# A change to a kernel

A Trainium2 kernel in raw Bass. Each change is traced through the code before it is run; then its result is given, and at the end why.

## The inputs

From the reference program:

~~~python
D_MODEL = 1024
BATCH = 1
SEQ = 1024
DEPTH = 2
GRID_W = 64
CTX_LEN = 256
N_HEADS = 8
N_KV_HEADS = 2
HEAD_DIM = 64
GROUP = N_HEADS // N_KV_HEADS
ATTN_W = N_HEADS * HEAD_DIM
KV_W = N_KV_HEADS * HEAD_DIM
SHORT_W = 512
SHORT_K = 3
CONF_W = 512
CONF_K = 31
N_BRANCH = 3
Q_BLOCK = 128
ROPE_THETA = 10000.0
RMS_EPS = 1e-6
LN_EPS = 1e-5
SPLIT_SIZES = (ATTN_W, KV_W, KV_W, ATTN_W,
               SHORT_W, SHORT_W, SHORT_W, SHORT_W,
               CONF_W, CONF_W, CONF_W,
               N_BRANCH * D_MODEL)
D_IN = sum(SPLIT_SIZES)
K_LO = ATTN_W
V_HI = ATTN_W + 2 * KV_W
kernel_name = "hybrid_gqa_shortconv_conformer_dit_block"
_drawn_inputs = setup_inputs
def setup_inputs(seed: int = 0) -> dict:
    key = jax.random.key(seed)
    ks = jax.random.split(key, 24)
    f32 = jnp.float32
    beta = (8.0 * DEPTH) ** -0.25
    def nrm(k, shape, scale):
        return jax.random.normal(k, shape, f32) * scale
    return {
        "x": nrm(ks[0], (BATCH, SEQ, D_MODEL), 1.0),
        "c": nrm(ks[1], (BATCH, D_MODEL), 1.0),
        "ctx": nrm(ks[2], (BATCH, CTX_LEN, D_MODEL), 1.0),
        "c_ctx": nrm(ks[3], (D_MODEL,), 1.0),
        "w_mod": nrm(ks[4], (DEPTH, D_MODEL, 3 * D_MODEL), D_MODEL ** -0.5),
        "b_mod": nrm(ks[5], (DEPTH, 3 * D_MODEL), 0.02),
        "w_in": nrm(ks[6], (DEPTH, D_MODEL, D_IN), D_MODEL ** -0.5),
        "q_gain": 1.0 + nrm(ks[7], (DEPTH, HEAD_DIM), 0.02),
        "k_gain": 1.0 + nrm(ks[8], (DEPTH, HEAD_DIM), 0.02),
        "w_proj_attn": nrm(ks[9], (DEPTH, ATTN_W, D_MODEL), beta * ATTN_W ** -0.5),
        "w_short_conv": nrm(ks[10], (DEPTH, SHORT_K, SHORT_W), SHORT_K ** -0.5),
        "w_proj_short": nrm(ks[11], (DEPTH, SHORT_W, D_MODEL), beta * SHORT_W ** -0.5),
        "w_conf_dw": nrm(ks[12], (DEPTH, CONF_K, CONF_W), CONF_K ** -0.5),
        "b_conf_dw": nrm(ks[13], (DEPTH, CONF_W), 0.02),
        "conf_ln_g": 1.0 + nrm(ks[14], (DEPTH, CONF_W), 0.02),
        "conf_ln_b": nrm(ks[15], (DEPTH, CONF_W), 0.02),
        "w_proj_conf": nrm(ks[16], (DEPTH, CONF_W, D_MODEL), beta * CONF_W ** -0.5),
        "b_proj_conf": nrm(ks[17], (DEPTH, D_MODEL), 0.02),
        "w_out": nrm(ks[18], (DEPTH, D_MODEL, D_MODEL), beta * D_MODEL ** -0.5),
        "post_ln_g": 1.0 + nrm(ks[19], (DEPTH, D_MODEL), 0.02),
        "post_ln_b": nrm(ks[20], (DEPTH, D_MODEL), 0.02),
    }
def setup_inputs(seed=0):
    import zlib
    import numpy as np
    out = dict(_drawn_inputs(seed))
    spreads = {}
    factors = {'ctx': 8.0,
     'c_ctx': 6.027,
     'b_mod': 6.147,
     'q_gain': 8.0,
     'k_gain': 8.0,
     'b_conf_dw': 8.0,
     'conf_ln_g': 58.661,
     'conf_ln_b': 53.441,
     'b_proj_conf': 35.364}
    for name, (base, spread) in spreads.items():
        noise = np.random.default_rng([zlib.crc32(name.encode()), seed]).standard_normal(out[name].shape)
        drawn = base * np.exp(spread * noise) if base else spread * noise
        out[name] = __import__('jax').numpy.asarray(drawn.astype(out[name].dtype))
    for name, factor in factors.items():
        out[name] = (out[name] * factor).astype(out[name].dtype)
    return out
~~~

## The kernel

This version passes the check below. Parts that the changes do not touch are left out, as marked.

~~~python
from contextlib import ExitStack
import numpy as np
import concourse.bass as bass
from concourse import mybir
F32 = mybir.dt.float32
F32R = mybir.dt.float32r
ACT = mybir.ActivationFunctionType
ALU = mybir.AluOpType
AX_X = mybir.AxisListType.X
P = 128
D = 1024
KD = D // P
LAT, CTX = 1024, 256
TALL = LAT + CTX
NTOK = TALL // P
DEPTH = 2
GRID_W = 64
HD = 64
NKV = 2
W3 = 512
KW = W3 // P
SHORT_K, CONF_K = 3, 31
SPAD, CPAD = SHORT_K // 2, CONF_K // 2
ALPHA = (2.0 * DEPTH) ** 0.25
# ... lines 25 to 28 left out
TL = [TALL] + [LAT] * (DEPTH - 1)
# ... lines 30 to 41 left out
I_QKV, I_G, I_ZA, I_CONF, I_SHORT, I_ZC, I_M, I_OUT, NJ = 0, 6, 30, 34, 42, 58, 62, 86, 102
N_PRE = 8
J0 = [0, NJ + N_PRE]
GRP = 512
V_PG, V_PB, V_BPC, V_CG, V_CB, V_BDW = 0, 8, 16, 24, 28, 32
# ... lines 47 to 49 left out
NV = V_BM + 3 * KD
# ... lines 51 to 53 left out
O_OMEAN, O_OVAR = (9, 11), (10, 12)
SLOT = (0, 1536)
TB = (3072, 3584)
FB = (0, 512)
PT0 = (1024, 3072)
S0 = 1536
O0 = 3584
TAPS = [t for t in range(CONF_K) if t != CPAD]
N_TAP = KW * len(TAPS)
TAPS_CONF, TAPS_SH, TAPS_SB = 12, 8, 10
def chunks(n):
    return [(c, min(512, n - c)) for c in range(0, n, 512)]
def segs(T):
    return [(0, LAT, 0)] + ([(LAT, CTX, 1)] if T > LAT else [])
def op_width(l, op):
# ... lines 69 to 74 stand in the diff
            c0, w = group(l, g)
            return [(c0 + c, m) for c, m in chunks(w)]
    return chunks(op_width(l, op))
def pieces(l, op):
    n = sum(len(op_cols(a, b)) for a in range(DEPTH) for b in range(N_OPS) if (a, b) < (l, op))
    return [(n + i, c, m) for i, (c, m) in enumerate(op_cols(l, op))]
def last_piece(l, op):
    return pieces(l, op)[-1][0]
def qkv_width(l, i):
    return TALL if i in (0, 5) else TL[l]
def wide(i):
    return W3 if I_M <= i < I_OUT else D
def tile_of(n):
    l = 0 if n < NJ else 1
    return l, n - J0[l]
def is_kept(n):
    l, i = tile_of(n)
    return l == DEPTH - 1 and i >= I_OUT + KD
# ... lines 93 to 129 left out
def steps_of(l):
    return [(un, kt) for un, u in enumerate(att_units(l)) for kt in range(u[3])]
# ... lines 132 to 135 left out
def pt_table():
# ... lines 137 to 140 left out
    for l in range(DEPTH):
# ... lines 142 to 153 left out
def fill_table(l):
    points = [(("a", i), n) for i, n in enumerate((32, 32, 12, 20))] + [(("p", i), 24) for i in range(4)]
# ... lines 156 to 159 left out
    out, at, used, want = {}, 0, 0, 0
    for key, n in points:
        want += 512 * n
        first = at
# ... lines 164 to 166 left out
        out[key] = (first, at)
    out["e", 1] = (at, len(cols))
    return out
FILL = [fill_table(l) for l in range(DEPTH)]
# ... lines 171 to 183 left out
def build(nc, hT_in, cvec, wmod, w8, w4, vecs, gains, rope, ident_in, outT):
    with ExitStack() as ctx:
        def sem(name):
            return ctx.enter_context(nc.semaphore(name))
# ... lines 188 to 228 left out
        Z = [at("Z0", [P, KD, GRP], F32, rX), at("Z1", [P, KD, TALL - GRP], F32, rX + KD * GRP * 4)]
# ... lines 230 to 261 left out
        ones = small("ones", [P, P])
        vec = small("vec", [P, DEPTH, NV])
# ... lines 264 to 272 left out
        eps = small("eps", [P, 1])
# ... lines 274 to 276 left out
        PS = ctx.enter_context(nc.psum_tensor("PS", [P, 4096], F32))
        hT1 = nc.dram_tensor("hT1", [KD, P, TALL], F32, kind="Internal").ap()
# ... lines 279 to 281 left out
        def tbank(f, n):
            return PS[:, TB[f % 2]:TB[f % 2] + n]
# ... lines 284 to 306 left out
        t_done = sem("piece_done")
        t_free = [sem(f"piece_read{i}") for i in range(2)]
        s_rawfree = sem("raw_free")
        s_mean = sem("ln_mean")
# ... lines 311 to 355 left out
        s_lacc = sem("ln_square_added")
        s_csum = sem("ln_sum")
        s_dev = sem("ln_deviation")
        s_lsq = sem("ln_square")
        s_std = sem("ln_std")
        s_norm = sem("ln_normalised")
        s_hact = sem("conf_activated")
        s_z = sem("z_ready")
        s_hn = sem("h_normalised")
        s_hst = sem("h_stored")
        s_outst = sem("out_stored")
# ... lines 367 to 372 left out
        def wait_slot(eng, n):
            eng.wait_ge(sfree[n % 2], jobs_of(n))
        @block.sync
        def _(sp):
            def load(n):
# ... lines 378 to 381 left out
                elif i < 0:
                    src = w8[l, I_G + N_G + i]
                else:
                    src = w8[l, i if i < I_M else N_WIN + (i - I_OUT) % KD]
                if n >= 2:
                    sp.wait_ge(wsplit[n % 2], n // 2 * 2)
                sp.dma_start(wraw[n % 2][:, :w], src).then_inc(wland[n % 2], 16)
            sp.dma_start(craw[:], cvec).then_inc(s_c, 16)
            sp.dma_start(ident[:], ident_in).then_inc(s_c, 16)
            sp.dma_start(vec[:], vecs).then_inc(s_c, 16)
            for k in range(KD):
                sp.dma_start(wmA[k][:], wmod[0, k][:, :2 * D]).then_inc(s_wm[k], 16)
            load(0)
            for j in range(KD):
                sp.dma_start(hL[j][:], hT_in[j]).then_inc(s_hin[j], 16)
            load(1)
            sp.dma_start(cosT[0][:], rope[0]).then_inc(s_rope, 16)
            sp.dma_start(sinT[0][:], rope[1]).then_inc(s_rope, 16)
            sp.dma_start(gain[:], gains[0]).then_inc(s_gain, 16)
            for l in range(DEPTH):
                j0 = J0[l]
                T = TL[l]
                for i in range(2, I_CONF):
                    load(j0 + i)
                    if l > 0 and i == 2:
                        for t, d in enumerate((0, 1, 4, 5)):
                            sp.wait_ge(s_norm, 20 * l)
                            sp.dma_start(e[d][:, :TALL], tabs[t]).then_inc(s_tabl, 16)
                def load_mod(turn, ks):
                    a, part = ((0, 2), (1, 0), (1, 1), (1, 2))[turn]
                    if turn > 0:
                        sp.wait_ge(s_wmu, KD * (turn + 1))
                    for k in ks:
                        sp.dma_start(wmB[k][:], wmod[a, k][:, part * D:(part + 1) * D]).then_inc(s_wmb, 16)
                if l == 0:
                    wait_job(sp, I_ZA)
                for i in range(KW):
# ... lines 419 to 421 left out
                    sp.wait_ge(s_yaf, KW * l + i + 1)
                    sp.dma_start(yAd[i][:, :T], e[2 + i % 2][:, :T]).then_inc(s_yast[i % 2], 16)
                if l + 1 < DEPTH:
                    for p in range(2):
                        sp.wait_ge(s_yast[p], 8 * KW * (l + 1))
                    sp.wait_ge(s_tab, 4)
                    sp.dma_start(cosT[1][:], rope[0]).then_inc(s_rope, 16)
                    sp.dma_start(sinT[1][:], rope[1]).then_inc(s_rope, 16)
                    sp.dma_start(gain[:], gains[l + 1]).then_inc(s_gain, 16)
# ... lines 431 to 434 left out
                def load_gate(q):
                    if q < 2:
                        sp.wait_ge(s_yb, KW * (l + 1))
                    else:
                        sp.wait_ge(s_gp, N_G * l + q - 1)
                    sp.dma_start(e[2 + q % 2][:, :T], graw[q][:, :T]).then_inc(s_gl[q % 2], 16)
                def load_ya(i):
                    if i < 2:
                        sp.wait_ge(s_lacc, 20 * l + KW)
                        for p in range(2):
                            sp.wait_ge(s_yast[p], 8 * KW * (l + 1))
                    else:
                        sp.wait_ge(s_ya, KW * l + i - 1)
                    sp.dma_start(e[i % 2][:, :T], yAd[i][:, :T]).then_inc(s_yal[i % 2], 16)
                for q in range(N_G):
# ... lines 450 to 453 left out
                    elif q > 1:
# ... lines 455 to 460 left out
                src = hT_in if l == 0 else hT1
                if l > 0:
                    sp.wait_ge(s_hst, 16 * 2 * KD)
                for g in range(2):
                    c0, w = group(l, g)
                    for j in range(KD):
                        if not is_kept(j0 + I_OUT + g * KD + j):
                            load(j0 + I_OUT + g * KD + j)
                        if j >= 2:
                            sp.wait_ge(s_z, KD * (2 * l + g) + j - 1)
                        elif g == 0:
                            sp.wait_ge(s_gp, N_G * (l + 1) - 1 + j)
                        sp.dma_start(e[2 + j % 2][:, c0:c0 + w], src[j][:, c0:c0 + w]).then_inc(s_hin[j], 16)
# ... lines 474 to 480 stand in the diff
                l, i = tile_of(n)
                w, par, nh = wide(i), n % 2, n // 2
                hi, lo = split_of(n)
                pool.wait_ge(wland[par], nh * 16 + 16)
                if l == DEPTH - 1 and i >= I_OUT:
                    wait_job(pool, J0[l] + (I_M if i < I_OUT + 2 else I_OUT) - 1)
                elif n >= 2:
                    if is_gate(n - 2):
                        pool.wait_ge(f_done, chunks_until(n - 2))
                    else:
                        wait_job(pool, n - 2)
                for a in range(2):
# ... lines 493 to 495 left out
                    nc.gpsimd.tensor_tensor(lo[:, s], wraw[par][:, s],
                                            hi[:, s].bitcast(F32), ALU.subtract).then_inc(wsplit[par], 1)
            def table(turn, g, dst, tab):
                pool.wait_ge(s_rope, 32 * (turn + 1))
                pool.wait_ge(s_gain, 16 * (turn + 1))
                nc.gpsimd.tensor_tensor(
                    dst[:, :TALL].rearrange("p (t c) -> p t c", c=P),
                    tab[:].rearrange("p (t c) -> p t c", c=P),
                    gain[:, g:g + 1, :].broadcast_to([P, NTOK, P]), ALU.mult).then_inc(s_tab, 1)
            nc.gpsimd.memset(ones[:], 1.0 / D).then_inc(s_ones, 1)
            nc.gpsimd.memset(mhalf[:], -0.5).then_inc(s_ones, 1)
            nc.gpsimd.memset(eps[:], LN_EPS).then_inc(s_ones, 1)
# ... lines 508 to 511 left out
            for l in range(DEPTH):
                j0 = J0[l]
# ... lines 514 to 572 left out
                for n in range(I_CONF + 2, I_CONF + 6):
                    split(j0 + n)
                    if l + 1 < DEPTH:
# ... lines 576 to 581 left out
                for n in range(j0 + I_CONF + 6, J0[l + 1] + 2 if l + 1 < DEPTH else j0 + I_OUT + KD):
                    split(n)
        @block.tensor
        def _(pe):
            mmul = nc.tensor.matmul
            def products(n, T, k, hi, lo, first, last, which=(0, 1, 2), c0=0, s0=0):
                at = SLOT[n % 2] + s0
                w_hi, w_lo = split_of(n)
                for a in which:
                    w, x = ((w_hi, hi), (w_lo, hi), (w_hi, lo))[a]
                    for c, m in chunks(T):
                        ins = mmul(PS[:, at + c:at + c + m], w[:, k * P:(k + 1) * P], x[:, k, c0 + c:c0 + c + m],
                                   start=(first and a == 0), stop=(last and a == 2))
# ... lines 595 to 631 left out
            def piece_wait(f):
                if f >= 2:
                    wait_piece(pe, f - 2)
            def turn_piece(l, op, i, srcs):
                f, c, n = pieces(l, op)[i]
                piece_wait(f)
                for t in range(n // P):
                    ins = nc.tensor.transpose(tbank(f, n)[:, t * P:(t + 1) * P], srcs(c // P + t), ident[:])
                ins.then_inc(t_done, 1)
            def stat(l, op, src, which=(0, 1, 2)):
                for f, c, n in [p for i, p in enumerate(pieces(l, op)) if i in which]:
                    piece_wait(f)
                    mmul(tbank(f, n), ones[:], src[:, c:c + n], start=True, stop=True).then_inc(t_done, 1)
# ... lines 645 to 667 left out
            for l in range(DEPTH):
# ... lines 669 to 753 left out
                def pv(step):
# ... lines 755 to 761 left out
                    for a, x in enumerate((PTh, PTl)):
                        ins = mmul(PS[:, O0:O0 + 512], Vt[:, k0 + kt, g, :], x[b][:],
# ... lines 764 to 780 left out
                for h in range(4):
                    scores(0, h)
                    if h == 3:
                        for f, _, _ in pieces(l, O_V):
# ... lines 785 to 788 left out
                for step, (un, kt) in enumerate(order):
# ... lines 790 to 824 left out
                def mean_inside(k):
                    if k in (2, 3, 5):
                        pe.wait_ge(s_csum, 6 * l + 1)
                        stat(l, O_CMEAN, e[4], ((2, 3, 5).index(k),))
                job(j0 + I_ZC + 3, T, Uh, Ul, mean_inside)
                def var_inside(k):
                    if k >= 1:
                        pe.wait_ge(s_csum, 6 * l + 2)
# ... lines 833 to 844 left out
                def sums_inside(mean_job, var_job, j):
                    def hook(k):
                        if (j, k) == mean_job:
                            pe.wait_ge(s_csum, 6 * l + 3)
                            stat(l, O_OMEAN[0], e[4])
                        if (j, k) == var_job:
                            pe.wait_ge(s_csum, 6 * l + 4)
                            stat(l, O_OVAR[0], e[5])
                    return hook
                nxt = l + 1 < DEPTH
                c0, w = group(l, 0)
                n0 = j0 + I_OUT
# ... lines 857 to 868 left out
                for j in range(2, KD):
                    job(j0 + I_OUT + j, w, Mh[l], Ml[l])
                c0, w = group(l, 1)
                for j in range(KD):
                    job(j0 + I_OUT + KD + j, w, Mh[l], Ml[l], sums_inside((0, 3), (2, 4) if nxt else (3, 1), j), c0)
                def last_mean():
                    pe.wait_ge(s_csum, 6 * l + 5)
                    stat(l, O_OMEAN[1], e[4])
                if nxt:
                    wait_slot(pe, j0 + NJ - 2)
                    pe.wait_ge(s_u, 2 * KD)
                    for i in range(N_PRE):
                        for r in range(24):
                            if (i, r) == (0, 20):
                                last_mean()
                            if (i, r) == (4, 8):
                                pe.wait_ge(s_csum, 6 * l + 6)
# ... lines 886 to 900 stand in the diff
            act.wait_ge(s_c, 48)
            act.wait_ge(s_ones, 4)
            fn(csilu[:, :, 0:2], craw[:], ACT.Silu).then_inc(s_csilu, 1)
            def u_high_float(l, j, src, dst, c0, w):
                for a, m, who in segs(TALL):
                    lo, hi = max(a, c0), min(a + m, c0 + w)
                    if lo < hi:
                        ins = fn(dst[:, lo:hi], src[:, lo - c0:hi - c0], ACT.Identity,
                                 scale=mod[:, l, KD + j, who:who + 1], bias=mod[:, l, j, who:who + 1])
                ins.then_inc(s_um[0], 1)
            act.wait_ge(s_mod, 1)
            for j in range(KD):
# ... lines 913 to 916 left out
                fn(Uh[:, j, :], hL[j][:], ACT.Copy).then_inc(s_ufp, 1)
            for l in range(DEPTH):
                j0 = J0[l]
                T = TL[l]
                xb = chunk_base(l)
                def evac(n):
                    wait_job(act, j0 + n)
                    if n >= 2:
                        act.wait_ge(t_done, last_piece(l, QKV_OPS[n - 2]) + 1)
                    Tn = qkv_width(l, n)
                    fn(fc[n % 2][:, :Tn], slot(n % 2, Tn), ACT.Copy).then_inc(sfree[n % 2], 1)
                    wait_slot(act, j0 + n)
                    act.sem_inc(s_fc, 1)
                def copy_pieces(op, dst, scale=1.0):
                    for f, c, n in pieces(l, op):
                        act.wait_ge(t_done, f + 1)
                        fn(dst[:, c:c + n], tbank(f, n), ACT.Copy, scale=scale).then_inc(t_free[f % 2], 1)
                    wait_piece(act, f)
                def square(op):
# ... lines 936 to 941 left out
                    fn(sq[:, :Tn], raw[i % 2][:, :Tn], ACT.Square).then_inc(s_sq, 1)
                def k_hi():
                    for f, c, n in pieces(l, O_KT):
                        act.wait_ge(t_done, f + 1)
                        for g in range(NKV):
                            fn(kT[0:HD, g, c:c + n], tbank(f, n)[g * HD:(g + 1) * HD], ACT.Copy).then_inc(s_khi, 1)
                def v_hi(which):
                    for f, c, n in [pieces(l, O_V)[i] for i in which]:
                        act.wait_ge(t_done, f + 1)
                        fn(Vt[:, c // P:(c + n) // P, :, 0:HD],
                           tbank(f, n).rearrange("p (t g d) -> p t g d", g=NKV, d=HD), ACT.Copy).then_inc(s_vhi, 1)
                def gate_out(key):
                    for chunk in done_chunks(l, key):
# ... lines 955 to 960 left out
                        fn(stg[x % 2][:, :m], PS[:, FB[x % 2]:FB[x % 2] + m], ACT.Copy).then_inc(f_free, 1)
# ... lines 962 to 968 left out
                if l > 0:
                    act.wait_ge(s_hst, 16 * 2 * KD)
# ... lines 971 to 982 left out
                def q_hi(un):
                    bank, n = PT[l, "q", un, 0]
                    act.wait_ge(pt_done[bank], n + 1)
                    fn(qTh[un % 2][:], PS[:, PT0[bank]:PT0[bank] + 512], ACT.Copy,
                       scale=HD ** -0.5).then_inc(pt_hi[bank], 1)
                def exps(un, h):
# ... lines 989 to 992 left out
                    fn(Pr[:, g, h, :nk * P], PS[:, s0:s0 + nk * P], ACT.Exp, bias=nm[:, m:m + 1],
                       accum_out=rs[:, g, h:h + 1]).then_inc(s_exp, 1)
                def o_copy(un):
                    act.wait_ge(s_pv, ub + un + 1)
                    fn(ob[HD:P], PS[HD:P, O0:O0 + 512], ACT.Copy).then_inc(s_oc, 1)
# ... lines 998 to 1009 left out
                for step, (un, kt) in enumerate(steps_of(l)):
# ... lines 1011 to 1013 left out
                    fn(PTh[(sb + step) % 3][:], PS[:, PT0[bank]:PT0[bank] + 512], ACT.Copy).then_inc(pt_hi[bank], 1)
# ... lines 1015 to 1034 left out
                for i in range(KW):
# ... lines 1036 to 1038 left out
                    fn(e[4 + i % 2][:, :T], slot(i % 2, T), ACT.Silu).then_inc(sfree[i % 2], 1)
# ... lines 1040 to 1044 left out
                for i in range(KW):
# ... lines 1046 to 1048 left out
                    fn(e[0][:, :T], slot(0, T), ACT.Sigmoid).then_inc(sfree[0], 1)
                    if l + 1 < DEPTH:
                        for t in ((0,), (1, 2), (3,), ())[i]:
                            store_table(t)
                if l + 1 < DEPTH:
                    for p in range(2):
                        act.wait_ge(s_tabst[p], 32)
                for i in range(KW):
# ... lines 1057 to 1059 left out
                    fn(e[0][:, :T], slot(0, T), ACT.Copy).then_inc(sfree[0], 1)
# ... lines 1061 to 1063 left out
                    fn(e[4][:, :T], slot(0, T), ACT.Silu).then_inc(sfree[0], 1)
                    act.wait_ge(s_ybf, KW * l + i + 1)
                    fn(Yh[:, i, :T], e[3][:, :T], ACT.Copy).then_inc(s_ybh, 1)
                def silu_z(i):
# ... lines 1068 to 1070 left out
                    fn(hc[:, i, :T], slot(i % 2, T), ACT.Silu).then_inc(sfree[i % 2], 1)
                def squares(first, srcs):
                    for n, s in enumerate(srcs):
                        act.wait_ge(s_dev, first + n + 1)
                        if n >= 2:
                            act.wait_ge(s_lacc, first + n - 1)
                        fn(e[n % 2][:, :T], s, ACT.Square).then_inc(s_lsq, 1)
                def mean(op, nt):
                    copy_pieces(op, e[4], float(KD) / nt)
                    act.sem_inc(s_mean, 1)
                def root(op, nt):
                    for f, c, n in pieces(l, op):
                        act.wait_ge(t_done, f + 1)
                        fn(e[4][:, c:c + n], tbank(f, n), ACT.Sqrt, scale=float(KD) / nt,
                           bias=eps[:]).then_inc(t_free[f % 2], 1)
                    wait_piece(act, f)
                    act.sem_inc(s_std, 1)
# ... lines 1088 to 1090 left out
                mean(O_CMEAN, KW)
                squares(20 * l, [cv[:, i, :T] for i in range(KW)])
                silu_z(3)
                def attn_hi(i):
                    act.wait_ge(s_yal[i % 2], 16 * (2 * l + i // 2 + 1))
                    fn(YAh[l][:, i, :T], e[i % 2][:, :T], ACT.Copy).then_inc(s_yah, 1)
                def conf_act(i):
                    act.wait_ge(s_norm, 20 * l + i + 1)
                    fn(cv[:, i, :T], cv[:, i, :T], ACT.Silu, scale=vec[:, l, V_CG + i:V_CG + i + 1],
                       bias=vec[:, l, V_CB + i:V_CB + i + 1]).then_inc(s_hact, 1)
                def conf_hi(i):
                    wait_job(act, j0 + I_M + 7)
                    act.wait_ge(s_ycf, KW * l + i + 1)
                    fn(Yh[:, i, :T], cv[:, i, :T], ACT.Copy).then_inc(s_ych, 1)
                def merged_hi(j):
                    act.wait_ge(s_mgf, KD * l + j + 1)
                    fn(Mh[l][:, j, :T], e[4 + j % 2][:, :T], ACT.Copy).then_inc(s_mgh, 1)
                wait_job(act, j0 + I_ZC + 3)
                for q in range(N_G):
                    act.wait_ge(s_gl[q % 2], 16 * (N_G // 2 * l + q // 2 + 1))
                    fn(e[2 + q % 2][:, :T], e[2 + q % 2][:, :T], ACT.Sigmoid).then_inc(s_sg, 1)
                    if q == 2:
                        root(O_CVAR, KW)
# ... lines 1114 to 1125 left out
                nxt = l + 1 < DEPTH
                if l == 0:
                    act.wait_ge(s_mod, 5)
                def scaled(g, j):
                    n = j0 + I_OUT + g * KD + j
                    c0, w = group(l, g)
                    wait_job(act, n)
                    if j >= 2:
                        act.wait_ge(s_z, KD * (2 * l + g) + j - 1)
                    for a, m, who in segs(T):
                        lo, hi = max(a, c0), min(a + m, c0 + w)
                        if lo < hi:
                            ins = fn(e[j % 2][:, lo:hi], PS[:, SLOT[n % 2] + lo - c0:SLOT[n % 2] + hi - c0], ACT.Copy,
                                     scale=mod[:, l, 2 * KD + j, who:who + 1])
                    ins.then_inc(sfree[n % 2], 1)
                def group_squares(g, js):
                    c0, w = group(l, g)
                    first = 20 * l + KW + KD * g
                    for j in js:
                        act.wait_ge(s_dev, first + j + 1)
                        if j >= 2:
                            act.wait_ge(s_lacc, first + j - 1)
                        fn(e[j % 2][:, c0:c0 + w], Z[g][:, j, :w], ACT.Square).then_inc(s_lsq, 1)
                def new_h(g, js):
                    c0, w = group(l, g)
                    done = KD * (2 * l + g)
                    for j in js:
# ... lines 1153 to 1164 stand in the diff
                    if p > 0:
                        act.wait_ge(s_u, KD * (1 + g) + 2 * p - 1)
                    u_high_float(l + 1, 2 * p, Z[g][:, 2 * p, :], e[2], c0, w)
                    for j in (2 * p, 2 * p + 1):
                        act.wait_ge(s_um[j % 2], KD // 2 * (1 + g) + p + 1)
                        fn(Uh[:, j, c0:c0 + w], e[2 + j % 2][:, c0:c0 + w], ACT.Copy).then_inc(s_ufp, 1)
                def early_gate(i):
                    x = chunk_base(l + 1) - N_PRE + i
                    act.wait_ge(f_done, x + 1)
                    fn(stgP[i][:], PS[:, FB[x % 2]:FB[x % 2] + GRP], ACT.Copy).then_inc(f_free, 1)
                    act.wait_ge(f_free, x + 1)
                    act.dma_start(graw[N_G - N_PRE + i][:, :GRP], stgP[i][:]).then_inc(s_pst, 16)
                for j in range(KD):
                    scaled(0, j)
                mean(O_OMEAN[0], KD)
# ... lines 1180 to 1183 left out
                if nxt:
                    root(O_OVAR[0], KD)
# ... lines 1186 to 1193 left out
                    mean(O_OMEAN[1], KD)
# ... lines 1195 to 1200 left out
                    root(O_OVAR[1], KD)
# ... lines 1202 to 1206 left out
                    early_gate(6)
                    early_gate(7)
                    next_u(1, 2)
                    next_u(1, 3)
                    act.wait_ge(s_pst, 16 * N_PRE)
                else:
                    scaled(1, 2)
                    root(O_OVAR[0], KD)
                    scaled(1, 3)
                    scaled(1, 4)
                    new_h(0, range(4))
                    scaled(1, 5)
# ... lines 1219 to 1235 stand in the diff
            tt, stt, ts = nc.vector.tensor_tensor, nc.vector.scalar_tensor_tensor, nc.vector.tensor_scalar
            def mod_row(row, bank, turn):
                dve.wait_ge(s_wmu, KD * turn)
                nc.vector.tensor_copy(row[:], PS[:, bank:bank + 512]).then_inc(s_modrow, 1)
            def bias_of(l, part, n):
                return vec[:, l, V_BM + KD * part:V_BM + KD * part + 4 * n].rearrange(
                    "p (q m w) -> p q m w", m=4, w=1).broadcast_to([P, n, 4, 2])
            def mod_col(turn):
                l, part = ((0, 2), (1, 0), (1, 1), (1, 2))[turn]
                dve.wait_ge(s_modtr, turn + 2)
                cols = PS[:, TB[0]:TB[0] + 512].rearrange("p (m a q w) -> p a q m w", m=4, a=2, q=2, w=32)
                x = mod[:, l, KD * part:KD * part + KD].rearrange("p (q m) w -> p q m w", m=4)
# ... lines 1248 to 1256 left out
            cols = PS[:, TB[0]:TB[0] + 512].rearrange("p (m q w) -> p q m w", m=4, q=4, w=32)
# ... lines 1258 to 1260 left out
            def u_low_float(l, j, src, dst, c0, w):
                for a, m, who in segs(TALL):
                    lo, hi = max(a, c0), min(a + m, c0 + w)
                    if lo < hi:
                        ins = ts(dst[:, lo:hi], src[:, lo - c0:hi - c0], mod[:, l, KD + j, who:who + 1],
                                 mod[:, l, j, who:who + 1], ALU.mult, ALU.add)
                ins.then_inc(s_um[1], 1)
            dve.wait_ge(s_mod, 1)
            for j in range(KD):
# ... lines 1270 to 1273 left out
                tt(Ul[:, j, :], hL[j][:], Uh[:, j, :].bitcast(F32), ALU.subtract).then_inc(s_u, 1)
            for l in range(DEPTH):
                j0 = J0[l]
                T = TL[l]
                def mean_square(n, Tn):
# ... lines 1279 to 1281 left out
                    ts(ms[:, n % 2, :H2], ss[:, :H2], 1.0 / HD, RMS_EPS, ALU.mult, ALU.add).then_inc(s_ms, 1)
                def normed(n, Tn, A, B, dst):
                    H2 = 2 * Tn // P
                    dve.wait_ge(s_rstd, 5 * l + n + 1)
                    tt(qn[:, :Tn].rearrange("p (h d) -> p h d", d=HD),
                       raw[n % 2][:, :Tn].rearrange("p (h d) -> p h d", d=HD),
                       rstd[:, n % 2, :H2].rearrange("p (h o) -> p h o", o=1).broadcast_to([P, H2, HD]),
                       ALU.mult).then_inc(s_rawfree, 1)
# ... lines 1290 to 1294 left out
                    tt(qa[:, :Tn], qn[:, :Tn], A[:, :Tn], ALU.mult)
                    def pair(x, a):
                        return x[:, :Tn].rearrange("p (b a c) -> p b a c", a=2, c=HD // 4)[:, :, a, :]
                    tt(pair(qb, 0), pair(qn, 1), pair(B, 0), ALU.mult)
                    st.done(tt(pair(qb, 1), pair(qn, 0), pair(B, 1), ALU.mult))
# ... lines 1300 to 1307 left out
                def k_lo():
                    for i, (f, c, n) in enumerate(pieces(l, O_KT)):
                        for g in range(NKV):
                            dve.wait_ge(s_khi, 6 * l + 2 * i + g + 1)
                            ins = tt(kT[HD:P, g, c:c + n], tbank(f, n)[g * HD:(g + 1) * HD],
                                     kT[0:HD, g, c:c + n].bitcast(F32), ALU.subtract)
# ... lines 1314 to 1316 left out
                def v_lo(which):
                    for i in which:
                        f, c, n = pieces(l, O_V)[i]
                        dve.wait_ge(s_vhi, 3 * l + i + 1)
                        tt(Vt[:, c // P:(c + n) // P, :, HD:P].rearrange("p t g d -> p (t g) d"),
                           tbank(f, n).rearrange("p (h d) -> p h d", d=HD),
                           Vt[:, c // P:(c + n) // P, :, 0:HD].rearrange("p t g d -> p (t g) d").bitcast(F32),
                           ALU.subtract).then_inc(t_free[f % 2], 1)
# ... lines 1325 to 1329 left out
                if l > 0:
                    dve.wait_ge(s_hst, 16 * 2 * KD)
# ... lines 1332 to 1341 left out
                def q_lo(un):
                    bank, n = PT[l, "q", un, 0]
                    dve.wait_ge(pt_hi[bank], n + 1)
                    stt(qTl[un % 2][:], PS[:, PT0[bank]:PT0[bank] + 512], HD ** -0.5, qTh[un % 2][:].bitcast(F32),
                        ALU.mult, ALU.subtract).then_inc(pt_free[bank], 1)
                def maxes(un, h):
# ... lines 1348 to 1351 left out
                    nc.vector.reduce_max(nm[:, m:m + 1], PS[:, s0:s0 + nk * P], AX_X, negate=True).then_inc(s_nm, 1)
                def norm(un, h):
# ... lines 1354 to 1359 left out
                    ts(p, p, r, None, ALU.mult).then_inc(s_pn, 1)
# ... lines 1361 to 1378 left out
                for step, (un, kt) in enumerate(steps_of(l)):
# ... lines 1380 to 1383 left out
                    tt(PTl[b][:], PS[:, PT0[bank]:PT0[bank] + 512], PTh[b][:].bitcast(F32),
                       ALU.subtract).then_inc(pt_free[bank], 1)
# ... lines 1386 to 1399 left out
                for i in range(KW):
# ... lines 1401 to 1403 left out
                    tt(e[2 + i % 2][:, :T].rearrange("p (t c) -> p t c", c=P), qo[:, :T // P, i * P:(i + 1) * P],
                       e[4 + i % 2][:, :T].rearrange("p (t c) -> p t c", c=P), ALU.mult).then_inc(s_yaf, 1)
# ... lines 1406 to 1420 left out
                for i in range(KW):
# ... lines 1422 to 1437 left out
                    if l == 0 and i < 3:
                        mod_row(modrow, TB[1], i + 3)
                if l + 1 < DEPTH:
# ... lines 1441 to 1443 left out
                for i in range(KW):
# ... lines 1445 to 1447 left out
                    for c0, m, who in segs(T):
                        ins = tt(e[1][:, SPAD * (1 + who) + c0:SPAD * (1 + who) + c0 + m],
                                 PS[:, SLOT[1] + c0:SLOT[1] + c0 + m], e[0][:, c0:c0 + m], ALU.mult)
                    st.done(ins)
                    dve.sem_inc(sfree[1], 1)
                    for tap in range(SHORT_K):
                        wt = vec[:, l, V_WS + i * SHORT_K + tap:V_WS + i * SHORT_K + tap + 1]
                        for c0, m, who in segs(T):
                            x = e[1][:, SPAD * who + c0 + tap:SPAD * who + c0 + tap + m]
                            if tap == 0:
                                ins = ts(e[2][:, c0:c0 + m], x, wt, None, ALU.mult)
                            else:
                                ins = stt(e[2][:, c0:c0 + m], x, wt, e[2][:, c0:c0 + m], ALU.mult, ALU.add)
# ... lines 1461 to 1463 left out
                    st.done(tt(e[2][:, :T], slot(1, T), e[2][:, :T], ALU.mult))
                    dve.sem_inc(sfree[1], 1)
                    wait_slot(dve, n + 2)
                    tt(e[3][:, :T], e[2][:, :T], e[4][:, :T], ALU.mult).then_inc(s_ybf, 1)
                    conv_taps(TAPS_SB)
                    dve.wait_ge(s_ybh, KW * l + i + 1)
                    tt(Yl[:, i, :T], e[3][:, :T], Yh[:, i, :T].bitcast(F32), ALU.subtract).then_inc(s_yb, 1)
                def inverse_std(k, c0, w):
                    dve.wait_ge(s_std, k + 1)
                    st.done(nc.vector.reciprocal(e[4][:, c0:c0 + w], e[4][:, c0:c0 + w]))
                def add_square(j, first, c0, w):
                    dve.wait_ge(s_lsq, first + j + 1)
                    total, x = e[5][:, c0:c0 + w], e[j % 2][:, c0:c0 + w]
                    if j == 0:
                        nc.vector.tensor_copy(total, x).then_inc(s_lacc, 1)
                    else:
                        dve.wait_ge(s_lacc, first + j)
                        tt(total, total, x, ALU.add).then_inc(s_lacc, 1)
# ... lines 1482 to 1484 left out
                dve.sem_inc(s_csum, 1)
                dve.wait_ge(s_mean, 3 * l + 1)
                for i in range(KW):
                    tt(cv[:, i, :T], cv[:, i, :T], e[4][:, :T], ALU.subtract).then_inc(s_dev, 1)
# ... lines 1489 to 1491 left out
                dve.wait_ge(s_lacc, 20 * l + KW)
                dve.sem_inc(s_csum, 1)
                def conf_norm(i):
                    tt(cv[:, i, :T], cv[:, i, :T], e[4][:, :T], ALU.mult).then_inc(s_norm, 1)
                def conf_out(i):
                    dve.wait_ge(s_hact, KW * l + i + 1)
                    wait_slot(dve, j0 + I_ZC + i)
                    tt(cv[:, i, :T], cv[:, i, :T], hc[:, i, :T], ALU.mult).then_inc(s_ycf, 1)
                def attn_lo(i):
                    dve.wait_ge(s_yah, KW * l + i + 1)
                    tt(YAl[l][:, i, :T], e[i % 2][:, :T], YAh[l][:, i, :T].bitcast(F32), ALU.subtract).then_inc(s_ya, 1)
                def conf_lo(i):
                    dve.wait_ge(s_ych, KW * l + i + 1)
                    tt(Yl[:, i, :T], cv[:, i, :T], Yh[:, i, :T].bitcast(F32), ALU.subtract).then_inc(s_yc, 1)
                def merged_lo(j):
                    dve.wait_ge(s_mgh, KD * l + j + 1)
                    tt(Ml[l][:, j, :T], e[4 + j % 2][:, :T], Mh[l][:, j, :T].bitcast(F32), ALU.subtract).then_inc(s_mg, 1)
                for q in range(N_G):
# ... lines 1510 to 1513 left out
                    if q == KD:
                        dve.wait_ge(s_norm, 20 * l + KW)
                    y, gate, tmp = slot(n % 2, T), e[2 + q % 2][:, :T], e[4 + q % 2][:, :T]
                    if branch == 0:
                        tt(ACC[l][:, j, :T], y, gate, ALU.mult).then_inc(sfree[n % 2], 1)
                    elif branch == 1:
                        tt(tmp, y, gate, ALU.mult).then_inc(sfree[n % 2], 1)
                    else:
                        if j >= 2:
                            dve.wait_ge(s_mg, KD * l + j - 1)
                        stt(tmp, y, vec[:, l, V_BPC + j:V_BPC + j + 1], gate, ALU.add, ALU.mult).then_inc(sfree[n % 2], 1)
# ... lines 1525 to 1528 left out
                    elif branch == 2:
                        tt(tmp, ACC[l][:, j, :T], tmp, ALU.add).then_inc(s_mgf, 1)
                    if q == 2:
                        inverse_std(3 * l, 0, T)
# ... lines 1533 to 1543 left out
                    if q > 16:
                        merged_lo(q - 17)
                merged_lo(KD - 1)
                nxt = l + 1 < DEPTH
                def z_sum(g, j):
                    c0, w = group(l, g)
                    done = KD * (2 * l + g)
                    wait_slot(dve, j0 + I_OUT + g * KD + j)
                    dve.wait_ge(s_hin[j], 16 * (2 * l + g + 2))
                    stt(Z[g][:, j, :w], e[2 + j % 2][:, c0:c0 + w], ALPHA, e[j % 2][:, c0:c0 + w], ALU.mult,
                        ALU.add).then_inc(s_z, 1)
                    dve.wait_ge(s_z, done + j + 1)
# ... lines 1556 to 1564 stand in the diff
                    first = 20 * l + KW + KD * g
                    for j in js:
                        tt(Z[g][:, j, :w], Z[g][:, j, :w], e[4][:, c0:c0 + w], ALU.subtract).then_inc(s_dev, 1)
                        if j >= 1:
                            add_square(j - 1, first, c0, w)
                    if j == KD - 1:
                        add_square(j, first, c0, w)
                        dve.wait_ge(s_lacc, first + KD)
                        dve.sem_inc(s_csum, 1)
                def normalised(g, js):
                    c0, w = group(l, g)
                    for j in js:
                        tt(Z[g][:, j, :w], Z[g][:, j, :w], e[4][:, c0:c0 + w], ALU.mult).then_inc(s_norm, 1)
                def next_u(g, p):
                    c0, w = group(l, g)
                    dve.wait_ge(s_hn, KD * (2 * l + g) + 2 * p + 2)
                    if p > 0:
                        dve.wait_ge(s_u, KD * (1 + g) + 2 * p)
                    u_low_float(l + 1, 2 * p + 1, Z[g][:, 2 * p + 1, :], e[3], c0, w)
                    for j in (2 * p, 2 * p + 1):
                        dve.wait_ge(s_ufp, KD * (1 + g) + j + 1)
                        tt(Ul[:, j, c0:c0 + w], e[2 + j % 2][:, c0:c0 + w], Uh[:, j, c0:c0 + w].bitcast(F32),
                           ALU.subtract).then_inc(s_u, 1)
                for j in range(KD):
                    z_sum(0, j)
                dve.wait_ge(s_mean, 3 * l + 2)
# ... lines 1591 to 1594 left out
                if nxt:
                    inverse_std(3 * l + 1, *group(l, 0))
                    normalised(0, range(4))
# ... lines 1598 to 1600 left out
                    normalised(0, range(4, KD))
                    z_sum(1, 3)
                    next_u(0, 2)
                    next_u(0, 3)
                    for j in range(4, KD):
                        z_sum(1, j)
                else:
                    z_sum(1, 2)
                    inverse_std(3 * l + 1, *group(l, 0))
                    z_sum(1, 3)
                    normalised(0, range(4))
                    z_sum(1, 4)
# ... lines 1613 to 1635 stand in the diff
def _cols(v):
    return v.reshape(-1, P).T
def _rope():
    q = HD // 4
    freqs = (10000.0 ** (-np.arange(q, dtype=np.float32) / q)).astype(np.float32)
    n = np.arange(LAT)
    ar = (n // GRID_W).astype(np.float32)[:, None] * freqs
    ac = (n % GRID_W).astype(np.float32)[:, None] * freqs
    c = np.concatenate([np.cos(ar), np.cos(ar), np.cos(ac), np.cos(ac)], 1)
    s = np.concatenate([-np.sin(ar), np.sin(ar), -np.sin(ac), np.sin(ac)], 1)
    c = np.concatenate([c, np.ones((CTX, HD))], 0)
    s = np.concatenate([s, np.zeros((CTX, HD))], 0)
    both = np.stack([np.concatenate([x, x], 1) for x in (c, s)]).astype(np.float32)
    return np.ascontiguousarray(both.reshape(2, NTOK, P, P).transpose(0, 2, 1, 3)).reshape(2, P, TALL)
def kernel(**inputs):
# ... lines 1651 to 1654 left out
    for l in range(DEPTH):
# ... lines 1656 to 1670 left out
    feed = {
        "hT_in": hT,
        "cvec": np.stack([_cols(a["c"][0]), _cols(a["c_ctx"])], 2),
        "wmod": a["w_mod"].reshape(DEPTH, KD, P, 3 * D),
# ... lines 1675 to 1684 left out
    args.append(nc.dram_tensor("outT", (KD, P, LAT), F32, kind="ExternalOutput").ap())
    build(nc, *args)
    r = _run(nc, [arrays], core_ids=[0])
    return np.ascontiguousarray(r.results[0]["outT"].reshape(D, LAT).T).reshape(1, LAT, D)
~~~

## The check

Each version is built for the chip and then run in the instruction-level simulator with its race detector on. The run must end, and the outputs must be finite and agree with the reference within bounds. A version can fail by a data race, a semaphore race, a deadlock, NaN or inf, wrong values, a read of memory that it has not written, or a refusal by the build. The simulator fills memory that was never written with NaN and refuses most reads of bytes that still belong to an earlier tile. The race detector takes semaphore waits and drains, with what follows from them, as order. Queue order serves between TensorE's matmuls and transposes, except in the row-tile case below; on another engine it does not order a compute instruction's write after an earlier compute instruction's read, whatever the distance. It also counts as data races, when nothing orders them, two engines on one PSUM bank and 32-partition quadrant, reads included; two matmuls from different row tiles of one tiling mode into one bank and quadrant; and two Pool instructions in which different Q7 cores both read or both write the same 16 partitions, the cores being counted from each operand's start partition. A wait on an engine's compute instruction covers its earlier compute instructions. Most reads of SBUF or PSUM bytes last written under another tensor's name are refused, padding included.

## Change 1, to the kernel above

~~~diff
--- before.py
+++ after.py
@@ -69,6 +69,9 @@
     return TALL if l == 0 or op in (O_K, O_V, O_KT) else LAT
 def group(l, g):
     return (0, GRP) if g == 0 else (GRP, TL[l] - GRP)
+def halves(l):
+    w = group(l, 1)[1]
+    return [(0, w // 2), (w // 2, w // 2)]
 def op_cols(l, op):
     for g in range(2):
         if op in (O_OMEAN[g], O_OVAR[g]):
@@ -474,7 +477,16 @@
                 if l + 1 < DEPTH:
                     for n in range(j0 + NJ, J0[l + 1] + 2):
                         load(n)
-            sp.wait_ge(s_outst, 16 * 2 * KD)
+            c0, w = group(DEPTH - 1, 0)
+            for j in range(KD):
+                sp.wait_ge(s_hn, KD * 2 * (DEPTH - 1) + j + 1)
+                sp.dma_start(outT[j][:, c0:c0 + w], Z[0][:, j, :w]).then_inc(s_outst, 16)
+            c0, w = group(DEPTH - 1, 1)
+            for h, (x, m) in enumerate(halves(DEPTH - 1)):
+                for j in range(KD):
+                    sp.wait_ge(s_hn, KD * (2 * (DEPTH - 1) + 1 + h) + j + 1)
+                    sp.dma_start(outT[j][:, c0 + x:c0 + x + m], Z[1][:, j, x:x + m]).then_inc(s_outst, 16)
+            sp.wait_ge(s_outst, 16 * 3 * KD)
         @block.gpsimd
         def _(pool):
             def split(n):
@@ -886,15 +898,22 @@
                                 stat(l, O_OVAR[1], e[5])
                             gate_matmul(J0[l + 1] - N_PRE + i, chunk_base(l + 1) - N_PRE + i, r, 0, GRP)
                 else:
-                    last_mean()
+                    (f, c, n), = pieces(l, O_OMEAN[1])
+                    piece_wait(f)
+                    pe.wait_ge(s_csum, 6 * l + 5)
+                    mmul(tbank(f, n), ones[:], e[4][:, c:c + n], start=True, stop=False)
+                    pe.wait_ge(s_z, KD * (2 * l + 2))
+                    mmul(tbank(f, n), ones[:], Z[1][:, KD - 1, :n], start=False, stop=True).then_inc(t_done, 1)
                     (f, c, n), = pieces(l, O_OVAR[1])
                     piece_wait(f)
-                    for j in range(KD):
-                        pe.wait_ge(s_lsq, 20 * l + KW + KD + j + 1)
-                        ins = mmul(tbank(f, n), ones[:], e[j % 4][:, c:c + n], start=(j == 0), stop=(j == KD - 1))
-                        if j < KD - 4:
-                            ins.then_inc(s_lacc, 1)
-                    ins.then_inc(t_done, 1)
+                    for h, (x, m) in enumerate(halves(l)):
+                        for j in range(KD):
+                            pe.wait_ge(s_lsq, 20 * l + KW + KD * (1 + h) + j + 1)
+                            ins = mmul(tbank(f, n)[:, x:x + m], ones[:], e[j % 4][:, c + x:c + x + m],
+                                       start=(j == 0), stop=(j == KD - 1))
+                            if j < KD - 4:
+                                ins.then_inc(s_lacc, 1)
+                        ins.then_inc(t_done, 1)
         @block.scalar
         def _(act):
             fn = nc.scalar.activation
@@ -1153,12 +1172,9 @@
                         act.wait_ge(s_norm, 20 * l + KW + KD * g + j + 1)
                         fn(Z[g][:, j, :w], Z[g][:, j, :w], ACT.Identity, scale=vec[:, l, V_PG + j:V_PG + j + 1],
                            bias=vec[:, l, V_PB + j:V_PB + j + 1]).then_inc(s_hn, 1)
-                    for j in js:
+                    for j in js if nxt else ():
                         act.wait_ge(s_hn, done + j + 1)
-                        if nxt:
-                            act.dma_start(hT1[j][:, c0:c0 + w], Z[g][:, j, :w]).then_inc(s_hst, 16)
-                        else:
-                            act.dma_start(outT[j][:, c0:c0 + w], Z[g][:, j, :w]).then_inc(s_outst, 16)
+                        act.dma_start(hT1[j][:, c0:c0 + w], Z[g][:, j, :w]).then_inc(s_hst, 16)
                 def next_u(g, p):
                     c0, w = group(l, g)
                     new_h(g, (2 * p, 2 * p + 1))
@@ -1219,17 +1235,35 @@
                     new_h(0, range(4, KD))
                     for j in range(6, KD):
                         scaled(1, j)
-                    mean(O_OMEAN[1], KD)
                     c0, w = group(l, 1)
-                    first = 20 * l + KW + KD
-                    for j in range(KD):
-                        act.wait_ge(s_dev, first + j + 1)
-                        if j >= 4:
-                            act.wait_ge(s_lacc, first + j - 3)
-                        fn(e[j % 4][:, c0:c0 + w], Z[1][:, j, :w], ACT.Square).then_inc(s_lsq, 1)
-                    root(O_OVAR[1], KD)
-                    new_h(1, range(0, 4))
-                    new_h(1, range(4, KD))
+                    (f, c, n), = pieces(l, O_OVAR[1])
+                    def half_squares(h, js):
+                        x, m = halves(l)[h]
+                        first = 20 * l + KW + KD * (1 + h)
+                        for j in js:
+                            act.wait_ge(s_dev, first + j + 1)
+                            if j >= 4:
+                                act.wait_ge(s_lacc, 20 * l + KW + KD + 4 * h + j - 3)
+                            fn(e[j % 4][:, c0 + x:c0 + x + m], Z[1][:, j, x:x + m], ACT.Square).then_inc(s_lsq, 1)
+                    def half_root(h):
+                        x, m = halves(l)[h]
+                        act.wait_ge(t_done, f + 1 + h)
+                        fn(e[4][:, c0 + x:c0 + x + m], tbank(f, n)[:, x:x + m], ACT.Sqrt, bias=eps[:]).then_inc(s_std, 1)
+                    def half_h(h, js):
+                        x, m = halves(l)[h]
+                        for j in js:
+                            act.wait_ge(s_norm, 20 * l + KW + KD * (1 + h) + j + 1)
+                            fn(Z[1][:, j, x:x + m], Z[1][:, j, x:x + m], ACT.Identity,
+                               scale=vec[:, l, V_PG + j:V_PG + j + 1],
+                               bias=vec[:, l, V_PB + j:V_PB + j + 1]).then_inc(s_hn, 1)
+                    half_squares(0, range(KD))
+                    half_squares(1, range(6))
+                    half_root(0)
+                    half_squares(1, range(6, KD))
+                    half_h(0, range(6))
+                    half_root(1)
+                    half_h(0, range(6, KD))
+                    half_h(1, range(KD))
         @block.vector
         def _(dve):
             st = Steps(dve, c_dve)
@@ -1556,9 +1590,9 @@
                     total = e[4][:, c0:c0 + w]
                     if j == 1:
                         st.done(tt(total, Z[g][:, 0, :w], Z[g][:, 1, :w], ALU.add))
-                    elif j > 1:
+                    elif j > 1 and not (g == 1 and l + 1 == DEPTH and j == KD - 1):
                         st.done(tt(total, total, Z[g][:, j, :w], ALU.add))
-                    if j == KD - 1:
+                    if j == (KD - 2 if g == 1 and l + 1 == DEPTH else KD - 1):
                         dve.sem_inc(s_csum, 1)
                 def deviations(g, js):
                     c0, w = group(l, g)
@@ -1613,23 +1647,29 @@
                     normalised(0, range(4, KD))
                     for j in range(5, KD):
                         z_sum(1, j)
-                dve.wait_ge(s_mean, 3 * l + 3)
                 if nxt:
+                    dve.wait_ge(s_mean, 3 * l + 3)
                     deviations(1, range(KD))
                 else:
-                    c0, w = group(l, 1)
-                    for j in range(KD):
-                        tt(Z[1][:, j, :w], Z[1][:, j, :w], e[4][:, c0:c0 + w], ALU.subtract).then_inc(s_dev, 1)
-                    dve.wait_ge(s_dev, 20 * l + KW + 2 * KD)
-                inverse_std(3 * l + 2, *group(l, 1))
+                    (f, c, w), = pieces(l, O_OMEAN[1])
+                    dve.wait_ge(t_done, f + 1)
+                    for x, m in halves(l):
+                        for j in range(KD):
+                            tt(Z[1][:, j, x:x + m], Z[1][:, j, x:x + m], tbank(f, w)[:, x:x + m],
+                               ALU.subtract).then_inc(s_dev, 1)
+                    dve.wait_ge(s_dev, 20 * l + KW + 3 * KD)
+                    for h, (x, m) in enumerate(halves(l)):
+                        inverse_std(3 * l + 2 + h, c + x, m)
+                        for j in range(KD):
+                            tt(Z[1][:, j, x:x + m], Z[1][:, j, x:x + m], e[4][:, c + x:c + x + m],
+                               ALU.mult).then_inc(s_norm, 1)
                 if nxt:
+                    inverse_std(3 * l + 2, *group(l, 1))
                     normalised(1, range(2))
                     for p in range(4):
                         if p < 3:
                             normalised(1, (2 * p + 2, 2 * p + 3))
                         next_u(1, p)
-                else:
-                    normalised(1, range(KD))
 def _tiles(w):
     K, N = w.shape
     return np.ascontiguousarray(w.reshape(K // P, P, N // P, P).transpose(2, 1, 0, 3)).reshape(N // P, P, K)
~~~

### Trace

1. The diff, in order.
   - `halves(l)`: for l=1, `group(1, 1)` is (512, 512), giving (0, 256) and (256, 256).
   - SP: output DMAs move here, waiting on `s_hn`; final wait is `16 * 3 * KD`.
   - PE: the second group's mean becomes two accumulating matmuls (`e[4]`, then `Z[1][:, KD - 1]`); the variance is built in two column halves of one `tbank(f, n)`, with `t_done` raised per half.
   - ACT: `new_h` stores only if `nxt`; `half_squares`, `half_root`, `half_h` replace mean, squares, root and `new_h(1, ..)`.
   - DVE: `z_sum` skips the last add for the last group and raises `s_csum` at j=6; deviations read the mean from PSUM; inverse and normalisation go by halves.

2. SP counts. `s_hn` before layer 1 is 16, since layer 0 gives KD for each of two groups. Group 0 waits are 17 to 24. Half 0 waits are `8*(2+1+0)+j+1` = 25 to 32, half 1 waits 33 to 40. ACT raises `s_hn` once per `new_h(0, ..)` tile, then 8 per `half_h`. The order on ACT is half 0 j=0..5, then 6, 7, then half 1, so each threshold names its own tile. There are 24 DMAs, and only the full 384 is awaited on `s_outst`, which matches the Trainium skill's DMA page on waiting for the full increment. The SP counts agree.

3. Mean. Does the last term reach PE in time? At j=6 `st.done` follows the add and `dve.sem_inc(s_csum, 1)` makes it 6l+5, so `e[4]` holds seven terms. The second matmul waits `s_z >= KD*4 = 32`, the last z of layer 1, with `start=False` on the same columns, so it adds. `ones` is 1/1024, and the former scale `KD / nt` was 1 for this group. DVE then waits `t_done >= f + 1` and reads PSUM as the one PSUM input of `tensor_tensor`. The value is right and written before it is read.

4. Piece numbers. `O_OMEAN = (9, 11)` and `O_OVAR = (10, 12)`: with one chunk per piece the second mean is f=m and the second variance f=m+1, in opposite banks TB[0] and TB[1]. DVE's mean reads therefore lie in another bank than the variance matmuls. `piece_wait` on m+1 refers to the first group's variance, whose `root` raises `t_free`. The second mean raises no `t_free`, but no later piece waits for it.

5. Squares. `s_dev` stands at 20l+12 before the second group. Half 0 waits +1..+8, half 1 +9..+16, with DVE raising 16. `s_lacc` rises by one for j=0..3 of each half, so half 0 j=4..7 wait +1..+4 and half 1 j=4..7 wait +5..+8 over the base 20l+12. For half 1 j=0..3 the destination columns 768:1024 are disjoint from half 0's 512:768. Half 1 j=4 rewrites `e[0]` after the half-1 j=0 matmul. PE meets `s_lsq` in the same order, 20l+KW+8(1+h)+j+1. No cycle appears: half 0's squares need only half 0's matmuls, and `half_root(0)` needs only half 0's eight squares.

6. Deviation, inverse and normalisation on DVE. The wait `s_dev >= 20l+28` (=4+24) covers all sixteen subtractions. `inverse_std(3*l+2)` waits `s_std >= 6`, then 7; CVAR and OVAR[0] bring layer 1 to 5, and each `half_root` adds one. Overwriting Z after the squares read it: `s_std` follows `t_done`, which follows every square of that half. Closed.

7. The variance bank. `TB = (3072, 3584)`; each is a 512-word fp32 region, i.e. one 2 KiB bank. `tbank(f, n)[:, 0:256]` and `[:, 256:512]` are thus the same bank, on all 128 partitions. The half-1 j=0 `start=True` clears written-bits over the whole bank, but half 0 has finished accumulating and the data stays, as the Trainium skill's PSUM page says. The values survive.

8. Can ACT read half 0 while PE writes half 1? `half_root(0)` waits only `act.wait_ge(t_done, f + 1 + h)` with h=0, which is half 0's last matmul. PE goes straight on to half 1. On ACT the order is `half_squares(1, range(6))`, then `half_root(0)`. The square j=5 waits `s_lacc` for base+4+2, so half-1 matmuls j=0 and 1 are complete before it. Half-1 matmul j=5 waits only `s_lsq` of square 5, raised immediately before `half_root(0)`; once that lands, nothing holds it back. Matmuls j=2, 3, 4 likewise have no completion awaited by ACT before its Sqrt. So a PE write to columns 256:512 and the ACT read of columns 0:256 are unordered.

9. Is some ordering implied otherwise? Matmuls j=6 and j=7 wait for squares issued after `half_root(0)`, and a wait on an ACT compute instruction covers its earlier compute instructions, so those two are ordered. For j=2..5 the only PE-to-ACT signals are `s_lacc` on j=0..3 and `t_done` at the end; ACT's next `s_lacc` wait for j=2 comes with square 6, after the Sqrt. No edge covers them. The Trainium skill's PSUM page states that two engines on one bank and quadrant collide even at disjoint columns, and the check counts this as a data race.

10. The second root waits f+2, after every half-1 matmul, so it is clean. In SBUF, `half_root` writes `e[4]` after `t_done` for the mean matmul that read it, and DVE works on the other half's columns.

11. Weighing: values, counts and progress hold. The one fault is the unordered ACT read of the variance bank beside half-1 matmuls j=2..5, and j=5 becomes ready as `half_root(0)` does, so the overlap is likely as well as unordered. The forecast is a data race in the form of a PSUM bank conflict.

Verdict before the run: it fails with a data race (chance of passing: 5 in 100).

### Result

The version failed with a data race.

~~~text
PsumBankConflict: PSUM bank conflict (core 0): Activation READ(PS) and the earlier PE WRITE(PS) both use PSUM bank 7, partitions 0-31, and nothing orders them: the earlier instruction is PE instruction #13080 and engine Activation is only synchronized with PE instructions through #13078.
Prior Instruction I-17763 :  PE Matmult wait:S[ln_square]>=44 out=[dt.float32@PS_set+3840:[[4096, 128], [1, 256]]] in=[dt.float32@e3_118_set+768:[[1296, 128], [1, 256]], dt.float32@ones_160_set:[[128, 128], [1, 128]]] start_tensor_calc=False stop_tensor_calc=False tile_size=(128, 128) tile_position=(0, 0)  update:S[ln_square_added]++1
Current Instruction I-20398 : ACT Activation wait:S[piece_done]>=58 out=[dt.float32@e4_119_set+512:[[1296, 128], [1, 256]]] in=[dt.float32@PS_set+3584:[[4096, 128], [1, 256]], dt.float32@eps_171_set:[[1, 128], [1, 1]], 1, 0] func=ActivationFunctionType.Sqrt  update:S[ln_std]++1
~~~

## Trying a fix

Step 8 found it. Bank 7 is `TB[1]`; PE #13080, waiting `ln_square>=44`, is the half-1 j=3 matmul at 3840, while `half_root(0)` reads 3584 knowing PE through #13078, j=1. Half 1 needs its own bank; delaying the root would discard the intended overlap.

~~~diff
--- before.py
+++ after.py
@@ -285,4 +285,7 @@
         def tbank(f, n):
             return PS[:, TB[f % 2]:TB[f % 2] + n]
+        def var_half(f, h, m):
+            first = (TB[f % 2], PT0[0])[h]
+            return PS[:, first:first + m]
         def slot(par, T):
             return PS[:, SLOT[par]:SLOT[par] + T]
@@ -910,5 +913,5 @@
                         for j in range(KD):
                             pe.wait_ge(s_lsq, 20 * l + KW + KD * (1 + h) + j + 1)
-                            ins = mmul(tbank(f, n)[:, x:x + m], ones[:], e[j % 4][:, c + x:c + x + m],
+                            ins = mmul(var_half(f, h, m), ones[:], e[j % 4][:, c + x:c + x + m],
                                        start=(j == 0), stop=(j == KD - 1))
                             if j < KD - 4:
@@ -1249,5 +1252,5 @@
                         x, m = halves(l)[h]
                         act.wait_ge(t_done, f + 1 + h)
-                        fn(e[4][:, c0 + x:c0 + x + m], tbank(f, n)[:, x:x + m], ACT.Sqrt, bias=eps[:]).then_inc(s_std, 1)
+                        fn(e[4][:, c0 + x:c0 + x + m], var_half(f, h, m), ACT.Sqrt, bias=eps[:]).then_inc(s_std, 1)
                     def half_h(h, js):
                         x, m = halves(l)[h]
~~~

Half 1 moves to bank 2, at 1024; half 0 stays in bank 7 and the mean in bank 6. Earlier users of bank 2 are ordered before half 1 through `s_dev` on DVE, then `s_lsq` on ACT. No semaphore count or SBUF address changes. The remaining risk is a left-out user of bank 2 or a fault that the conflict hid; both look unlikely, so a pass is expected. Chance of passing: 90 in 100.

The patched version passed the check.

The run confirms the cause: with half 1 in bank 2 the conflict is gone and no second fault shows, though the patched version was not run on a chip. The patch cures the fault: it adds no wait and gives up no overlap. That bank 2 is free rests partly on left-out lines. Another place is `half_root(0)`, moved behind `half_squares(1, range(6, KD))` and waiting `f + 2`, at the cost of the overlap.

## Why change 1 failed

Two engines that access one PSUM bank and quadrant at the same time collide, even at disjoint columns, giving an error and mostly wrong read data; the check reports such a pair wherever nothing orders it. In the base kernel the variance raised one `t_done` after its last matmul, so `root` could not overlap the accumulation. A run on a chip can go wrong in this way when the two accesses overlap in time; none was made.

The trace in hindsight. The forecast was right. Step 8 decided it, and step 9 bounded the unordered matmuls to j=2..5, the range in which the matmul of the message lies.

The result settles the piece parity of step 4, which rested on left-out operation lists: the variance is in `TB[1]`. The body of `wait_piece` stays unprinted. On values and counts, steps 3 and 6 hold, and the pass of the patched version bears them out. Step 5 is too narrow where it says that `half_root(0)` needs only half 0's eight squares: that is true of its own wait, but on ACT it stands behind `half_squares(1, range(6))`, whose squares j=4 and 5 wait for half-1 matmuls j=0 and 1. Those matmuls need only squares issued earlier, so there is still no cycle.

To carry over. When two engines use different columns of one PSUM bank and quadrant, as where an accumulation is split into halves so that the first can be read early, check that the accesses of the one are ordered against those of the other, reads included, since disjoint columns still conflict.
